# A change to a kernel

A Trainium2 kernel in raw Bass for eight cores. Each change is traced through the code before it is run; then its result is given, and at the end why.

## The inputs

From the reference program:

~~~python
D_MODEL = 1024
BATCH = 1
SEQ = 1024
DEPTH = 1
N_HEADS = 8
HEAD_DIM = 64
ATTN_WIDTH = N_HEADS * HEAD_DIM
IDX_HEADS = 8
IDX_DIM = 64
IDX_SCALE = (IDX_HEADS ** -0.5) * (IDX_DIM ** -0.5)
TOPK_MAX = 256
Q_BLOCK = 128
POOL_WINDOWS = (2, 4, 8, 16)
POOL_GROUPS = len(POOL_WINDOWS)
POOL_WIDTH = 512
POOL_GROUP_WIDTH = POOL_WIDTH // POOL_GROUPS
N_BRANCHES = 2
D_FF = -(-8 * D_MODEL // (3 * 256)) * 256
RMS_EPS = 1e-6
NEG_BIG = -1e30
IN_COLS = (ATTN_WIDTH, HEAD_DIM, HEAD_DIM, IDX_HEADS * IDX_DIM, IDX_DIM, IDX_HEADS,
           POOL_WIDTH, N_BRANCHES * D_MODEL)
D_IN = int(sum(IN_COLS))
IN_SPLITS = [int(c) for c in np.cumsum(IN_COLS)[:-1]]
kernel_name = "hybrid_dsa_pool_gated_block"
_drawn_inputs = setup_inputs
def setup_inputs(seed: int = 0) -> dict:
    key = jax.random.key(seed)
    ks = jax.random.split(key, 16)
    f32 = jnp.float32
    def w(k, shape, fan_in):
        return jax.random.normal(k, shape, f32) * (fan_in ** -0.5)
    def gain(k, shape):
        return 1.0 + 0.02 * jax.random.normal(k, shape, f32)
    L = DEPTH
    return {
        "x": jax.random.normal(ks[0], (BATCH, SEQ, D_MODEL), f32),
        "norm_mix": gain(ks[1], (L, D_MODEL)),
        "w_in": w(ks[2], (L, D_MODEL, D_IN), D_MODEL),
        "q_norm": gain(ks[3], (L, HEAD_DIM)),
        "k_norm": gain(ks[4], (L, HEAD_DIM)),
        "w_pool_group": w(ks[5], (L, POOL_GROUPS, POOL_GROUP_WIDTH, POOL_GROUP_WIDTH), POOL_GROUP_WIDTH),
        "pool_scale": gain(ks[6], (L, POOL_WIDTH)),
        "w_branch_attn": w(ks[7], (L, ATTN_WIDTH, D_MODEL), ATTN_WIDTH),
        "w_branch_pool": w(ks[8], (L, POOL_WIDTH, D_MODEL), POOL_WIDTH),
        "w_out": w(ks[9], (L, D_MODEL, D_MODEL), D_MODEL),
        "norm_ffn": gain(ks[10], (L, D_MODEL)),
        "w_ffn_gate": w(ks[11], (L, D_MODEL, D_FF), D_MODEL),
        "w_ffn_up": w(ks[12], (L, D_MODEL, D_FF), D_MODEL),
        "w_ffn_down": w(ks[13], (L, D_FF, D_MODEL), D_FF),
    }
def setup_inputs(seed=0):
    import zlib
    import numpy as np
    out = dict(_drawn_inputs(seed))
    spreads = {}
    factors = {'q_norm': 8.0, 'k_norm': 8.0, 'pool_scale': 5.833, 'norm_ffn': 4.348}
    for name, (base, spread) in spreads.items():
        noise = np.random.default_rng([zlib.crc32(name.encode()), seed]).standard_normal(out[name].shape)
        drawn = base * np.exp(spread * noise) if base else spread * noise
        out[name] = __import__('jax').numpy.asarray(drawn.astype(out[name].dtype))
    for name, factor in factors.items():
        out[name] = (out[name] * factor).astype(out[name].dtype)
    return out
~~~

## The kernel

This version passes the check below. Parts that the changes do not touch are left out, as marked.

~~~python
from contextlib import ExitStack
import numpy as np
import concourse.bass as bass
from concourse import mybir
F32 = mybir.dt.float32
F32R = mybir.dt.float32r
F16 = mybir.dt.float16
BF16 = mybir.dt.bfloat16
I32 = mybir.dt.int32
U8 = mybir.dt.uint8
ALU = mybir.AluOpType
ACT = mybir.ActivationFunctionType
AX = mybir.AxisListType
CORES = 8
P = 128
S = 1024
D = 1024
KD = D // P
HALF = 512
HD = 64
NH = 8
IH = 8
AW = NH * HD
KA = AW // P
POOL_WINDOWS = (2, 4, 8, 16)
G = len(POOL_WINDOWS)
NT = S // P
F = 2816
FB = 256
NB = F // FB
KEEP = 256
RMS_EPS = 1e-6
IDX_SCALE = (IH ** -0.5) * (HD ** -0.5)
SLOPES = [2.0 ** (-8.0 * (h + 1) / NH) for h in range(NH)]
MASKED = -3.0e38
# ... lines 36 to 39 left out
QUARTER = HALF // 2
ONE_STEP = 1.25 * 2.0 ** -24
K = 4
RUN = P // K
HALO = max(POOL_WINDOWS)
BEFORE = K * HALO
EXT = BEFORE + P
# ... lines 47 to 54 stand in the diff
FIRST_GROUP = 1 + max(u for u, (_, g) in enumerate(UNITS) if g == 0)
OUT_BANKS = (1, 3)
KEY_BANKS = (3, 0)
C_Q, C_K, C_V, C_QI = 0, AW, AW + HD, AW + 2 * HD
C_KI = C_QI + IH * HD
C_WI = C_KI + HD
C_U = C_WI + IH
C_GA = C_U + G * P
C_GP = C_GA + D
UNIT = 2048
EARLY = [f"{name}.{k}" for name in ("qi", "q", "u", "gp1", "gp0", "ga0", "ga1", "bp", "ba") for k in range(2)]
EARLY += [f"wo{j}.{k}" for k in range(2) for j in range(2)]
FFN = ["gu0.0", "gu0.1"]
for _b in range(NB):
    FFN += ([f"gu{_b + 1}.0", f"gu{_b + 1}.1"] if _b + 1 < NB else []) + [f"down{_b}"]
ITEMS = EARLY + FFN
AT = {name: n for n, name in enumerate(ITEMS)}
N_EARLY = len(EARLY)
RING = 11
# ... lines 74 to 76 left out
S_GAIN, S_GAIN2, S_GQ, S_GK, S_PSC, S_POS = 0, KD, 2 * KD, 2 * KD + 1, 2 * KD + 2, 2 * KD + 2 + G
N_SMALL = S_POS + 1
def hybrid_block(nc):
    def given(name, shape):
        return nc.dram_tensor(name, shape, F32, kind="ExternalInput").ap()
    x_tiles = given("x_tiles", [NT, P, KD * P])
    x_halo = given("x_halo", [K * HALO, D])
# ... lines 84 to 90 stand in the diff
    out = nc.dram_tensor("out", [P, D], F32, kind="ExternalOutput").ap()
    with ExitStack() as ctx:
# ... lines 93 to 98 stand in the diff
            return a
        ring_at = place["at"]
        ring = sb("ring", [P, RING, UNIT])
        after_ring = place["at"]
        place["at"] = ring_at
        ring_lo = sb("ring_lo", [P, RING, UNIT], F32R)
        assert place["at"] == after_ring
        ki_hi, ki_lo = sb("ki_hi", [P, S], F32R), sb("ki_lo", [P, S], F32R)
        qi_st = sb("qi_st", [P, IH, P], F32R)
        scores = sb("scores", [P, S])
# ... lines 109 to 113 left out
        high = sb("high", [P, HIGH, UNIT], F32R)
# ... lines 115 to 117 left out
        small = sb("small_sb", [P, N_SMALL])
        gq = sb("gq", [P, 1])
        inv_count = sb("inv_count_sb", [P, G, P])
        w_wi = sb("w_wi_sb", [P, KD, IH])
        w_group = sb("w_group_sb", [P, G, P])
        kv_nat = sb("kv_nat", [P, NT, 2 * HD])
        ki_dup = sb("ki_dup", [P, NT, 2, HD])
        h_at = place["at"]
# ... lines 126 to 132 stand in the diff
        reached = sb("reached", [P, S], U8, 1)
        g_at = place["at"]
        g_pool, g_attn = sb("g_pool", [P, D]), sb("g_attn", [P, D])
        after_g = place["at"]
# ... lines 137 to 144 left out
        own_hi, own_lo = sb("own_hi", [P, KD, P], F32R), sb("own_lo", [P, KD, P], F32R)
        assert place["at"] == after_own
        place["at"] = g_at
        gate_hi1 = sb("gate_hi1", [P, UNIT], F32R)
        assert place["at"] == after_g
        place["at"] = after_own
        ms, rs = sb("ms", [P, NT + 1]), sb("rs", [P, NT + 1])
        ssq2 = sb("ssq2", [P, 1])
        ss_rows, ms_rows, rs_rows = sb("ss_rows", [P, 2]), sb("ms_rows", [P, 2]), sb("rs_rows", [P, 2])
# ... lines 154 to 159 stand in the diff
        signs, still_needed, step = sb("signs", [P, 1]), sb("still_needed", [P, 1]), sb("step", [P, 1])
        kept_from = sb("kept_from", [P, 1])
        negative, threshold = (sb(name, [P, 1], I32) for name in ("negative", "threshold"))
        kss, krs = sb("kss", [P, NT]), sb("krs", [P, NT])
        qss, qrs = sb("qss", [P, NH]), sb("qrs", [P, NH])
        row_max, neg_max = sb("row_max", [P, len(UNITS)]), sb("neg_max", [P, len(UNITS)])
        row_sum, row_inv = sb("row_sum", [P, len(UNITS)]), sb("row_inv", [P, len(UNITS)])
        heads_out = sb("heads_out", [P, 2, HD])
# ... lines 168 to 174 stand in the diff
        place["at"] = shared
        kn = sb("kn", [P, NT, 2, HD])
        relu = sb("relu", [P, len(SCORE_BANKS), HALF])
        q_nat, q_s = sb("q_nat", [P, AW]), sb("q_s", [P, NH, 2, HD])
# ... lines 179 to 183 left out
        place["at"] = max(place["at"], shared + 4 * (2 * S + 2 * NT * HG * P + KA * P + UNIT))
# ... lines 185 to 189 left out
        probs_t = sb("probs_t", [P, HG * 2, NT, P])
# ... lines 191 to 206 left out
        h2_f = sb("h2_f", [P, KD, P])
        h2_hi, h2_lo = sb("h2_hi", [P, KD, P], F32R), sb("h2_lo", [P, KD, P], F32R)
# ... lines 209 to 218 left out
        junk_k = sb("junk_k", [P, NT, HD])
# ... lines 220 to 222 left out
        ps = ctx.enter_context(nc.psum_tensor("ps", [P, 8, HALF], F32))
        def pair(b):
            return ps[:, b:b + 2, :].rearrange("p b n -> p (b n)")
        def turned(u):
            return pair(4) if UNITS[u][0] > 1 else ps[:, 4 + u % 2 if u else 6, :]
        def sums_at(t):
# ... lines 229 to 236 stand in the diff
        weights_used, key_done, sq_done, small_landed = sem("weights_used"), sem("key_done"), sem("sq_done"), sem("small_landed")
        key_landed = [sem(f"key_landed{k}") for k in range(4)]
        rows_landed = [sem(f"rows_landed{j}") for j in range(2)]
        wi_landed, own_landed = sem("wi_landed"), sem("own_landed")
        count_landed, group_landed, y_done, y_stored = sem("count_landed"), sem("group_landed"), sem("y_done"), sem("y_stored")
        set_up, ones_ready, iota_done, ident_ready = sem("set_up"), sem("ones_ready"), sem("iota_done"), sem("ident_ready")
        ms_done, rs_done, rowsq_done = sem("ms_done"), sem("rs_done"), sem("rowsq_done")
        rowscaled_done, rowturn_done = sem("rowscaled_done"), sem("rowturn_done")
        msrows_done, rsrows_done, mark_ready, kv_done = sem("msrows_done"), sem("rsrows_done"), sem("mark_ready"), sem("kv_done")
# ... lines 246 to 252 left out
        kih_done, sqr_done, qih_done = sem("kih_done"), sem("sqr_done"), sem("qih_done")
        is_done, acc_done, relu_done, gq_done = sem("is_done"), sem("acc_done"), sem("relu_done"), sem("gq_done")
# ... lines 255 to 261 left out
        wi_done, qil_done, widx_done, kil_done = sem("wi_done"), sem("qil_done"), sem("widx_done"), sem("kil_done")
        spread_done, bias_done, qk_done, attn_done = sem("spread_done"), sem("bias_done"), sem("qk_done"), sem("attn_done")
        ba_first, merged_done, t2_done, lo_done = sem("ba_first"), sem("merged_done"), sem("t2_done"), sem("lo_done")
        h2l_done, actl_done, y_first, masks_done = sem("h2l_done"), sem("actl_done"), sem("y_first"), sem("masks_done")
# ... lines 266 to 272 stand in the diff
        lastlo_done = sem("lastlo_done")
        lg_done, ri_done, gated_done = sem("lg_done"), sem("ri_done"), sem("gated_done")
        engines = ctx.enter_context(nc.Block())
        def landed(eng, n):
            eng.wait_ge(w_landed[n % RING], 16 * (n // RING + 1))
        def tile_landed(eng, t, quarter):
            if t == 0:
                eng.wait_ge(first_landed[quarter], 16)
            elif quarter == 0:
# ... lines 282 to 284 left out
        def wide(name):
            return chunks(ring[:, AT[name] % RING, :], 4)
        def deep(name):
            return chunks(ring[:, AT[name] % RING, :], 2)
        @engines.sync
        def _(sp):
            def load_tile(t):
                if t >= 4:
                    sp.wait_ge(key_done, t - 3)
                    sp.wait_ge(sq_done, t - 3)
                sp.dma_start(x_t[:, t % 4, :, :], chunks(x_tiles[t], KD)).then_inc(x_landed[t % 4], 16)
            def load_unit(n):
# ... lines 297 to 305 stand in the diff
            load_tile(3)
            sp.dma_start(m_pool[0:K * HALO, :], x_halo).then_inc(rows_landed[1], 16)
            for t in range(4, NT):
# ... lines 309 to 311 left out
            sp.dma_start(w_wi[:], w_wi_in).then_inc(wi_landed, 16)
            load_unit(2)
            load_unit(3)
            sp.dma_start(inv_count[:].rearrange("p g n -> p (g n)"),
                         inv_count_in.broadcast_to([P, G * P])).then_inc(count_landed, 16)
            sp.dma_start(w_group[:], w_group_in).then_inc(group_landed, 16)
            for n in range(4, len(ITEMS)):
                load_unit(n)
                if n == AT["ga1.1"] + RING:
                    sp.wait_ge(weights_used, AT["ga1.1"] + 1)
                    sp.dma_start(x_own[:], x_rows).then_inc(own_landed, 16)
            for j in range(2):
                sp.wait_ge(y_done, j + 1)
                sp.dma_start(out[:, j * HALF:(j + 1) * HALF], y[:, j * HALF:(j + 1) * HALF]).then_inc(y_stored, 16)
            sp.wait_ge(y_stored, 32)
        @engines.gpsimd
        def _(pool):
# ... lines 329 to 331 left out
            pool.iota(key_minus_row[:], [[1, S]], base=0, channel_multiplier=0,
                      allow_small_or_imprecise_dtypes=True).then_inc(iota_done, 1)
# ... lines 334 to 336 left out
            def tile_norm(t):
                pool.wait_ge(ms_done, t + 1)
                pool.tensor_tensor(rs[:, t:t + 1], ms[:, t:t + 1], minus_half[:, 0:1], ALU.pow).then_inc(rs_done, 1)
            def rows_norm(j):
                n = ROW_PARTS[j]
                pool.wait_ge(rowsq_done, j + 1)
                pool.tensor_scalar(ms_rows[0:n, j:j + 1], ss_rows[0:n, j:j + 1], 1.0 / D, RMS_EPS, ALU.mult, ALU.add).then_inc(msrows_done, 1)
                pool.wait_ge(msrows_done, j + 1)
                pool.tensor_tensor(rs_rows[0:n, j:j + 1], ms_rows[0:n, j:j + 1], minus_half[0:n, 0:1], ALU.pow).then_inc(rsrows_done, 1)
            for t in range(NT):
                tile_norm(t)
# ... lines 348 to 353 stand in the diff
            pool.wait_ge(kms_done, 1)
            pool.tensor_tensor(krs[:], kss[:], minus_half[:, 0:NT], ALU.pow).then_inc(krs_done, 1)
            pool.wait_ge(krs_done, 1)
            for o in range(2):
# ... lines 358 to 364 stand in the diff
                landed(pool, AT[SPLIT[n]])
                pool.tensor_copy(gate_hi[n], ring[:, slot, :]).then_inc(gateh_done, 1)
                pool.wait_ge(gateh_done, n + 1)
                pool.tensor_tensor(ring_lo[:, slot, :], ring[:, slot, :], gate_hi[n].bitcast(F32), ALU.subtract).then_inc(gatel_done, 1)
            pool.wait_ge(is_done, len(INDEXED))
            gate_parts(0)
            pool.wait_ge(qnat_done, 2)
            pool.tensor_tensor(q_sq[:].rearrange("p g n -> p (g n)"), q_nat[:], q_nat[:], ALU.mult).then_inc(qsq_done, 1)
            pool.wait_ge(qsq_done, 1)
            heads = chunks(q_sq[:].rearrange("p g n -> p (g n)"), NH)
            width = HD // 2
            while width > 1:
                pool.tensor_tensor(heads[:, :, 0:width], heads[:, :, 0:width], heads[:, :, width:2 * width], ALU.add).then_inc(qsum_done, 1)
                pool.wait_ge(qsum_done, HD.bit_length() - width.bit_length())
                width //= 2
            pool.tensor_tensor(qss[:], heads[:, :, 0], heads[:, :, 1], ALU.add).then_inc(qsum_done, 1)
            pool.wait_ge(qsum_done, HD.bit_length() - 1)
            pool.tensor_scalar(qss[:], qss[:], 1.0 / HD, RMS_EPS, ALU.mult, ALU.add).then_inc(qms_done, 1)
# ... lines 383 to 385 left out
            for o in range(2):
                pool.tensor_tensor(q_s[:, :, o, :], chunks(q_nat[:], NH), qrs[:].unsqueeze(2).broadcast_to([P, NH, HD]),
                                   ALU.mult).then_inc(qs_done, 1)
# ... lines 389 to 391 left out
            for g, w in enumerate(POOL_WINDOWS):
                pool.wait_ge(upad_done, 2 * (g + 1))
                src, d, k, at = u_pad[:, g], 1, 0, HALO - w
                while d < w:
                    pool.tensor_tensor(win[k][:, :, at + 2 * d - 1:], src[:, :, at + 2 * d - 1:],
                                       src[:, :, at + d - 1:HALO + RUN - d], ALU.add).then_inc(win_done, 1)
# ... lines 398 to 400 left out
                pool.tensor_tensor(src[:, :, HALO:], src[:, :, HALO:], chunks(inv_count[:, g, :], K),
                                   ALU.mult).then_inc(win_done, 1)
                sums += 1
                pool.wait_ge(win_done, sums)
                pool.tensor_tensor(chunks(pooled[:, g, :], K), src[:, :, HALO:], u_pad[:, g, :, HALO:],
                                   ALU.subtract).then_inc(pooled_done, 1)
                pool.wait_ge(pooled_done, g + 1)
            for half in range(2):
# ... lines 409 to 411 left out
                pool.tensor_tensor(k_lo[:, cols], k_f[:, cols], k_hi[:, cols].bitcast(F32), ALU.subtract).then_inc(kl_done, 1)
# ... lines 413 to 415 left out
            pool.tensor_tensor(q_st[HD:P], q_f[HD:P], q_st[HD:P].bitcast(F32), ALU.subtract).then_inc(ql_done, 1)
            def output_parts(n):
# ... lines 418 to 421 left out
                pool.tensor_tensor(ring_lo[:, slot, :], ring[:, slot, :], wo_hi[n].bitcast(F32), ALU.subtract).then_inc(wol_done, 1)
# ... lines 423 to 429 left out
            for j in range(2):
                cols = slice(j * HALF, (j + 1) * HALF)
                pool.wait_ge(bpool_done, j + 1)
                pool.tensor_tensor(m_pool[:, cols], m_pool[:, cols], g_pool[:, cols], ALU.mult).then_inc(mpool_done, 1)
# ... lines 434 to 437 left out
            pool.tensor_tensor(rs[:, NT:NT + 1], ms[:, NT:NT + 1], minus_half[:, 0:1], ALU.pow).then_inc(rs2_done, 1)
            f = len(FFN) - 1
            slot, part = (N_EARLY + f) % RING, slice(0, UNIT // 2)
            pool.wait_ge(hi_done, f + 1)
            pool.tensor_tensor(ring_lo[:, slot, part], ring[:, slot, part], high[:, (f + 2) % HIGH, part].bitcast(F32),
                               ALU.subtract).then_inc(lastlo_done, 1)
        @engines.scalar
        def _(act):
            def key_out(t):
                act.wait_ge(key_done, t + 1)
                act.wait_ge(rs_done, t + 1)
                src, norm = ps[:, 4 + t % 4, :], rs[:, t:t + 1]
                act.activation(kv_nat[:, t, :], src[:, 0:2 * HD], ACT.Copy, scale=norm).then_inc(kv_done, 1)
# ... lines 451 to 454 left out
            def index_keys(half):
                act.wait_ge(kit_done, 4 * (half + 1))
                act.activation(ki_hi[:, half * HALF:(half + 1) * HALF], ps[:, 2 + half, :], ACT.Copy).then_inc(kih_done, 1)
            for j in range(4):
                act.dma_start(x_t[:, 0, 2 * j:2 * j + 2, :], chunks(x_tiles[0], KD)[:, 2 * j:2 * j + 2]).then_inc(first_landed[j], 16)
# ... lines 460 to 478 left out
            def index_queries(b):
                act.wait_ge(qi_made, b + 1) if b < IH // 2 - 1 else used(act, "qi.1")
                for o in range(2):
                    rows = slice(o * HD, (o + 1) * HD)
                    act.activation(qi_st[rows, 2 * b + o, :], ps[rows, QI_BANKS[b], 0:P], ACT.Copy).then_inc(qih_done, 1)
# ... lines 484 to 487 left out
            for i in range(len(INDEXED)):
                if i in QUERIES_AT:
                    index_queries(QUERIES_AT[i])
                act.wait_ge(is_done, i + 1)
                if i >= len(SCORE_BANKS):
                    act.wait_ge(acc_done, i - len(SCORE_BANKS) + 1)
                act.activation(relu[:, i % len(SCORE_BANKS), :], ps[:, SCORE_BANKS[i % len(SCORE_BANKS)], :],
                               ACT.Relu).then_inc(relu_done, 1)
            def keys_high(half, cols):
                act.wait_ge(kt_done, half + 1)
                act.activation(k_hi[:, half * HALF + cols.start:half * HALF + cols.stop], ps[:, KEY_BANKS[half], cols], ACT.Copy,
                               scale=small[:, S_GK:S_GK + 1]).then_inc(kh_done, 1)
            def keys_full(half, cols):
                act.activation(k_f[:, half * HALF + cols.start:half * HALF + cols.stop], ps[:, KEY_BANKS[half], cols], ACT.Copy,
                               scale=small[:, S_GK:S_GK + 1]).then_inc(kf_done, 1)
# ... lines 503 to 516 left out
            def pad_rows(g):
                act.wait_ge(u_first, 1) if g < 2 else used(act, "u.1")
                act.activation(u_pad[:, g, :, HALO:], chunks(padded(g)[:, BEFORE:], K), ACT.Copy).then_inc(upad_done, 1)
# ... lines 520 to 524 left out
            def queries_high(half):
                act.wait_ge(qt_done, 1)
                act.wait_ge(gq_done, 1)
                heads, src = queries(half)
                act.activation(q_st[:, :, heads, :], src, ACT.Copy, scale=gq[:]).then_inc(qh_done, 1)
            def queries_full(half):
                heads, src = queries(half)
                act.activation(q_f[HD:P, :, heads, :], src[HD:P], ACT.Copy, scale=gq[HD:P, :]).then_inc(qf_done, 1)
# ... lines 533 to 537 left out
            def pool_map(g):
                act.wait_ge(group_done, 1)
                act.activation(pool_t[:, g, :], ps[:, 2, g * P:(g + 1) * P], ACT.Copy,
                               scale=small[:, S_PSC + g:S_PSC + g + 1]).then_inc(pt_done, 1)
# ... lines 542 to 566 left out
            act.wait_ge(kept_done, 2)
# ... lines 568 to 573 left out
            def branch_pool(j):
                act.wait_ge(bp_first, 1) if j == 0 else used(act, "bp.1")
                act.activation(m_pool[:, j * HALF:(j + 1) * HALF], ps[:, 6 + j, :], ACT.Copy).then_inc(bpool_done, 1)
# ... lines 577 to 582 left out
            def probs_out(u):
# ... lines 584 to 587 left out
                act.activation(probs_t[:, u % 4, 0:n, :], chunks(turned(u)[:, 0:n * P], n), ACT.Copy).then_inc(probst_done, 1)
# ... lines 589 to 606 left out
            for j in range(2):
                act.wait_ge(mt_done, j + 1)
                act.activation(merged_hi[:, 4 * j:4 * j + 4, :], chunks(ps[:, 2 * j, :], 4), ACT.Copy).then_inc(mergedt_done, 1)
# ... lines 610 to 617 left out
            act.activation(ms[:, NT:NT + 1], ssq2[:], ACT.Copy, scale=1.0 / D, bias=RMS_EPS).then_inc(ms2_done, 1)
            act.activation(warm[:], ones[:, 0:1], ACT.Silu)
            rounded = HIGH
            for b in range(NB):
# ... lines 622 to 626 left out
                act.activation(silu[:, b % 2, :], ps[:, 2 + b % 2, 0:FB], ACT.Silu, scale=rs[:, NT:NT + 1]).then_inc(silu_done, 1)
# ... lines 628 to 633 left out
                act.activation(act_hi[:, b % 2, :, :], chunks(ps[:, 4 + b % 2, 0:2 * P], 2), ACT.Copy).then_inc(acth_done, 1)
# ... lines 635 to 639 left out
        def _(pe):
# ... lines 641 to 704 left out
            def turn_rows(j):
# ... lines 706 to 708 left out
                for c in range(KD):
                    dst = ps[:, 3, c * n:(c + 1) * n] if j else ps[:, 1 + c // 4, (c % 4) * P:(c % 4 + 1) * P]
# ... lines 711 to 738 left out
            pe.wait_ge(ms_done, NT)
            def index_queries(b):
                if b == 1:
                    pe.wait_ge(kv_done, 3 * (NT - 1))
                if b == 2:
                    pe.wait_ge(kil_done, 1)
                last = narrow("qi", ps[:, QI_BANKS[b], 0:P], slice(b * P, (b + 1) * P), own, b == IH // 2 - 1)
                if b < IH // 2 - 1:
                    last.then_inc(qi_made, 1)
            index_queries(0)
            turn_index_key(NT - 3)
            turn_index_key(NT - 2)
            pe.wait_ge(wi_landed, 16)
            for c in range(KD):
                last = nc.tensor.matmul(ps[:, 1, 0:IH], own(c), w_wi[:, c, :], start=c == 0, stop=c == KD - 1)
            last.then_inc(wi_done, 1)
            turn_index_key(NT - 1)
# ... lines 756 to 761 left out
                    last.then_inc(kt_done, 1)
            pe.wait_ge(kv_done, 3 * NT)
            for i, (h, half) in enumerate(INDEXED):
# ... lines 765 to 781 stand in the diff
            turn_keys()
            for g in range(G):
                at = BEFORE - K * POOL_WINDOWS[g]
                last = narrow("u", ps[:, 7 - g // 2, (g % 2) * EXT + at:(g % 2 + 1) * EXT], slice(g * P, (g + 1) * P),
# ... lines 786 to 814 left out
            def distances(u):
                pe.wait_ge(bias_done, 1 if keys_of(u) <= HALF else 2)
# ... lines 817 to 840 left out
            def turn_heads(u):
                pe.wait_ge(scaled_done, u + 1)
                nc.tensor.transpose(ps[0:HD, 6 + u % 2, P:2 * P], heads_out[:, u % 2, :], ident[:]).then_inc(turned_done, 1)
# ... lines 844 to 883 left out
            branch("ba", OUT_BANKS[0], 0, attn_chunk, slice(2, 4)).then_inc(ba_first, 1)
            branch("ba", OUT_BANKS[1], 1, attn_chunk, slice(2, 4))
            def turn_merged(j):
                pe.wait_ge(merged_done, j + 1)
                turn(ps[:, 2 * j, :], merged[:, j * HALF:(j + 1) * HALF], 4).then_inc(mt_done, 1)
            def output(j, k, between=None):
# ... lines 890 to 894 left out
                dst = ps[:, 4 + j, :]
                for c in range(4):
                    if c == 2 and between is not None:
                        turn_x2(between)
                    nc.tensor.matmul(dst, merged_hi[:, 4 * k + c, :], hi[:, c, :], start=k == 0 and c == 0, stop=False)
                    nc.tensor.matmul(dst, merged_hi[:, 4 * k + c, :], lo[:, c, :], start=False, stop=False)
                pe.wait_ge(mergedl_done, k + 1)
                for c in range(4):
                    last = nc.tensor.matmul(dst, merged_lo[:, 4 * k + c, :], hi[:, c, :], start=False, stop=k == 1 and c == 3)
                last.then_inc(weights_used, 1)
            def turn_x2(j):
                pe.wait_ge(x2_done, j + 1)
                turn(ps[:, j, :], x_own[:, j * HALF:(j + 1) * HALF], 4).then_inc(t2_done, 1)
# ... lines 908 to 913 left out
            def three(dst, s_hi, s_lo, m_hi, m_lo, first, last):
                nc.tensor.matmul(dst, s_hi, m_hi, start=first, stop=False)
                nc.tensor.matmul(dst, s_hi, m_lo, start=False, stop=False)
                return nc.tensor.matmul(dst, s_lo, m_hi, start=False, stop=last)
# ... lines 918 to 924 stand in the diff
            def gate_up(b, k):
                if b >= 2 and k == 0:
                    pe.wait_ge(act_done, b - 1)
# ... lines 928 to 930 left out
                dst = ps[:, 2 + b % 2, :]
                for c in range(4):
                    if b == k == 0 and c == 2:
                        turn_x2(1)
                    nc.tensor.matmul(dst, h2_hi[:, 4 * k + c, :], hi[:, c, :], start=k == 0 and c == 0, stop=False)
                    nc.tensor.matmul(dst, h2_hi[:, 4 * k + c, :], lo[:, c, :], start=False, stop=False)
                if b == 0:
                    pe.wait_ge(h2l_done, k + 1)
                for c in range(4):
                    last = nc.tensor.matmul(dst, h2_lo[:, 4 * k + c, :], hi[:, c, :], start=False, stop=k == 1 and c == 3)
# ... lines 941 to 947 left out
            def down(b, halves=(0, 1)):
                hi, lo = parts(f"down{b}", 2)
                pe.wait_ge(acth_done, b + 1)
# ... lines 951 to 956 stand in the diff
                    if j == 0 and b == NB - 1:
                        last.then_inc(y_first, 1)
                if 1 in halves:
# ... lines 960 to 962 left out
            for b in range(NB):
                if b + 1 < NB:
                    gate_up(b + 1, 0)
                turn_act(b)
                if b + 1 < NB:
                    gate_up(b + 1, 1)
                if b == NB - 1:
                    down(b - 1, (1,))
                down(b, (0,) if b == NB - 2 else (0, 1))
        @engines.vector
        def _(dve):
            def minus(dst, a, b):
# ... lines 975 to 991 stand in the diff
            for t in range(NT):
                dve.wait_ge(sq_done, t + 1)
                if t >= 2:
# ... lines 995 to 1000 stand in the diff
                    nc.vector.tensor_scalar(row_tiles[j][0:n, :], row_tiles[j][0:n, :], rs_rows[0:n, j:j + 1], None,
                                            ALU.mult).then_inc(rowscaled_done, 1)
                if t >= 1:
                    mean(t - 1)
                if t == 5:
                    dve.wait_ge(rowturn_done, 1)
                    for half in range(2):
                        part = slice(4 * half, 4 * half + 4)
                        nc.vector.tensor_tensor(h_t[:, part, BEFORE:], chunks(ps[:, 1 + half, :], 4), gain(S_GAIN + 4 * half, 4, P),
                                                ALU.mult).then_inc(ht_done, 1)
                if t == 6:
                    dve.wait_ge(rowturn_done, 2)
                    nc.vector.tensor_tensor(h_t[:, :, 0:BEFORE], chunks(ps[:, 3, :], KD), gain(S_GAIN, KD, K * HALO),
                                            ALU.mult).then_inc(ht_done, 1)
            mean(NT - 1)
            dve.wait_ge(masks_done, 2)
            nc.vector.scalar_tensor_tensor(key_minus_row[:], scores[:], PENALTY / MASKED, key_minus_row[:], ALU.mult,
                                           ALU.add).then_inc(masks_done, 1)
            dve.wait_ge(ident_ready, 1)
            for h in range(NH):
                nc.vector.tensor_scalar(spread[:, :, h, :], chunks(ident[:], K), SLOPES[h], None, ALU.mult).then_inc(spread_done, 1)
            def index_keys(half):
                cols = slice(half * HALF, (half + 1) * HALF)
                dve.wait_ge(kih_done, half + 1)
                minus(ki_lo[:, cols], ps[:, 2 + half, :], ki_hi[:, cols].bitcast(F32)).then_inc(kil_done, 1)
            def index_queries(b):
                for o in range(2):
                    rows, other = slice(o * HD, (o + 1) * HD), slice((1 - o) * HD, (2 - o) * HD)
                    dve.wait_ge(qih_done, 2 * b + o + 1)
                    minus(qi_st[other, 2 * b + o, :], ps[rows, QI_BANKS[b], 0:P],
                          qi_st[rows, 2 * b + o, :].bitcast(F32)).then_inc(qil_done, 1)
            index_keys(0)
# ... lines 1033 to 1057 stand in the diff
            nc.vector.tensor_scalar(threshold[:], negative[:], 1 << TOP_BIT, None, ALU.bitwise_xor).then_inc(threshold_done, 1)
            dve.wait_ge(mark_ready, 1)
            for n, b in enumerate(range(TOP_BIT, -1, -1), 1):
                dve.wait_ge(threshold_done, n)
                count_reached(threshold[:].bitcast(F32), ALU.is_ge, counts, n + 1, slice(0, SPLIT_COLS),
                              (S - SPLIT_COLS - 2 * KEEP) / 2)
                dve.wait_ge(signs_counted, n)
                nc.vector.tensor_scalar(flip_mark, signs[:], 0.5, counts[:], ALU.mult, ALU.is_gt).then_inc(flips_done, 1)
# ... lines 1066 to 1070 left out
            count_reached(threshold[:].bitcast(F32), ALU.is_gt, above, TOP_BIT + 3)
            dve.wait_ge(step_done, 1)
            nc.vector.scalar_tensor_tensor(kept_from[:], above[:], float(KEEP), step[:], ALU.is_ge, ALU.mult).then_inc(kept_done, 1)
            dve.wait_ge(kept_done, 1)
            nc.vector.tensor_tensor(kept_from[:], threshold[:].bitcast(F32), kept_from[:], ALU.add).then_inc(kept_done, 1)
            dve.wait_ge(kept_done, 2)
            nc.vector.tensor_scalar(equal[:], scores[:], kept_from[:], None, ALU.is_equal).then_inc(select_step, 1)
            dve.wait_ge(select_step, 1)
            nc.vector.tensor_tensor_scan(rank[:], equal[:], equal[:], 0.0, ALU.add, ALU.max).then_inc(select_step, 1)
            dve.wait_ge(select_step, 2)
            dve.wait_ge(needed_done, 1)
            nc.vector.scalar_tensor_tensor(above[:], rank[:, S - 1:S], 0.5, still_needed[:], ALU.mult, ALU.add).then_inc(select_step, 1)
            dve.wait_ge(select_step, 3)
            for half in range(2):
                cols = slice(half * HALF, (half + 1) * HALF)
                nc.vector.scalar_tensor_tensor(rank[:, cols], rank[:, cols], above[:], sign_out[:, cols], ALU.is_gt,
                                               ALU.add).then_inc(select_step, 1)
# ... lines 1088 to 1090 left out
            def row_maximum(u):
# ... lines 1092 to 1094 left out
                nc.vector.tensor_scalar(neg_max[:, u:u + 1], row_max[:, u:u + 1], -1.0, None, ALU.mult).then_inc(nm_done, 1)
# ... lines 1096 to 1098 left out
            def scaled(u):
                dve.wait_ge(pv_done, u + 1)
                dve.wait_ge(ri_done, u + 1)
                nc.vector.tensor_scalar(heads_out[:, u % 2, :], ps[:, 6 + u % 2, 0:HD], row_inv[:, u:u + 1], None,
                                        ALU.mult).then_inc(scaled_done, 1)
# ... lines 1104 to 1123 left out
            def remainder(f, cols=slice(0, UNIT)):
                slot = (N_EARLY + f) % RING
                dve.wait_ge(hi_done, f + 1)
                minus(ring_lo[:, slot, cols], ring[:, slot, cols], high[:, (f + 2) % HIGH, cols].bitcast(F32)).then_inc(lo_done, 1)
            remainder(0)
            def merged_low(j):
                part = slice(4 * j, 4 * j + 4)
                dve.wait_ge(mergedt_done, j + 1)
                minus(merged_lo[:, part, :], chunks(ps[:, 2 * j, :], 4), merged_hi[:, part, :].bitcast(F32)).then_inc(mergedl_done, 1)
            dve.wait_ge(gattn_done, 3)
            for j in range(2):
                cols = slice(j * HALF, (j + 1) * HALF)
                dve.wait_ge(ba_first, 1) if j == 0 else used(dve, "ba.1")
                nc.vector.tensor_tensor(merged[:, cols], ps[:, OUT_BANKS[j], :], g_attn[:, cols], ALU.mult).then_inc(gated_done, 1)
                dve.wait_ge(gated_done, j + 1)
                dve.wait_ge(mpool_done, j + 1)
                nc.vector.tensor_tensor(merged[:, cols], merged[:, cols], m_pool[:, cols], ALU.add).then_inc(merged_done, 1)
# ... lines 1141 to 1146 left out
            def with_residual(j):
                cols = slice(j * HALF, (j + 1) * HALF)
                used(dve, f"wo{j}.1")
                nc.vector.tensor_tensor(x_own[:, cols], ps[:, 4 + j, :], x_own[:, cols], ALU.add).then_inc(x2_done, 1)
            def h2_full(j):
                dve.wait_ge(t2_done, j + 1)
                nc.vector.tensor_tensor(h2_f[:, 4 * j:4 * j + 4, :], chunks(ps[:, j, :], 4), gain(S_GAIN2 + 4 * j, 4, P),
                                        ALU.mult).then_inc(h2f_done, 1)
            def h2_low(j):
                part = slice(4 * j, 4 * j + 4)
                dve.wait_ge(h2h_done, j + 1)
                minus(h2_lo[:, part, :], h2_f[:, part, :], h2_hi[:, part, :].bitcast(F32)).then_inc(h2l_done, 1)
# ... lines 1159 to 1164 left out
            remainder(3)
            taken = HIGH
            dve.wait_ge(rs2_done, 1)
            for b in range(NB):
                if b == NB - 1:
                    remainder(len(FFN) - 1, slice(UNIT // 2, 3 * UNIT // 4))
                dve.wait_ge(silu_done, b + 1)
                if b >= 2:
                    dve.wait_ge(actturn_done, b - 1)
                nc.vector.scalar_tensor_tensor(act_nat[:, b % 2, :], ps[:, 2 + b % 2, FB:2 * FB], rs[:, NT:NT + 1],
                                               silu[:, b % 2, :], ALU.mult, ALU.mult).then_inc(act_done, 1)
# ... lines 1176 to 1188 stand in the diff
                        taken += 1
            for j in range(2):
                cols = slice(j * HALF, (j + 1) * HALF)
                dve.wait_ge(y_first, 1) if j == 0 else used(dve, FFN[-1])
                nc.vector.tensor_tensor(y[:, cols], ps[:, 6 + j, :], x_own[:, cols], ALU.add).then_inc(y_done, 1)
def chunked(w):
    return np.ascontiguousarray(w.reshape(-1, P, w.shape[1]).transpose(1, 0, 2))
def kernel(x, norm_mix, w_in, q_norm, k_norm, w_pool_group, pool_scale, w_branch_attn, w_branch_pool, w_out,
# ... lines 1197 to 1199 left out
    rows = np.asarray(x)[0]
    w = np.asarray(w_in)[0]
    gate, up, down = np.asarray(w_ffn_gate)[0], np.asarray(w_ffn_up)[0], np.asarray(w_ffn_down)[0]
    cols = {"qi": w[:, C_QI:C_QI + IH * HD], "q": w[:, C_Q:C_Q + AW], "u": w[:, C_U:C_U + G * P],
            "bp": np.asarray(w_branch_pool)[0], "ba": np.asarray(w_branch_attn)[0]}
    for j in range(2):
        cols[f"gp{j}"] = w[:, C_GP + j * HALF:C_GP + (j + 1) * HALF]
        cols[f"ga{j}"] = w[:, C_GA + j * HALF:C_GA + (j + 1) * HALF]
        cols[f"wo{j}"] = np.asarray(w_out)[0][:, j * HALF:(j + 1) * HALF]
    for b in range(NB):
        cols[f"gu{b}"] = np.concatenate([gate[:, b * FB:(b + 1) * FB], up[:, b * FB:(b + 1) * FB]], axis=1)
    units = {f"down{b}": chunked(down[b * FB:(b + 1) * FB]).reshape(P, UNIT) for b in range(NB)}
    for name, a in cols.items():
        for k in range(2):
            n = a.shape[0] // 2
# ... lines 1215 to 1221 stand in the diff
    }
    padded = np.concatenate([np.zeros((HALO, D), rows.dtype), rows])
    twice = [np.concatenate([np.asarray(a)[0]] * 2).reshape(P, 1) for a in (q_norm, k_norm)]
    in_maps, owns = [], []
    for core in range(CORES):
        starts = [k * (S // K) + core * RUN for k in range(K)]
        own = np.concatenate([np.arange(at, at + RUN) for at in starts])
        halos = np.concatenate([padded[[at + j for at in starts]] for j in range(HALO)])
        owns.append(own)
        counts = [1.0 / np.minimum(own + 1, width) for width in POOL_WINDOWS]
        in_maps.append(dict(
            shared,
            x_halo=np.ascontiguousarray(halos),
            x_rows=np.ascontiguousarray(rows[own]),
            inv_count=np.concatenate(counts).astype(np.float32).reshape(1, G * P),
            small=np.ascontiguousarray(np.concatenate(
                [np.asarray(norm_mix)[0].reshape(KD, P).T, np.asarray(norm_ffn)[0].reshape(KD, P).T, twice[0], twice[1],
                 np.asarray(pool_scale)[0].reshape(G, P).T, own.astype(np.float32).reshape(P, 1)], axis=1))))
# ... lines 1240 to 1246 left out
~~~

## The check

Each version is built for the chip and then run in the instruction-level simulator with its race detector on. The run must end, and the outputs must be finite and agree with the reference within bounds. A version can fail by a data race, a semaphore race, a deadlock, NaN or inf, wrong values, a read of memory that it has not written, or a refusal by the build. The simulator fills memory that was never written with NaN and refuses most reads of bytes that still belong to an earlier tile.

## Change 1, to the kernel above

~~~diff
--- before.py
+++ after.py
@@ -47,8 +47,9 @@
 ROW_PARTS = (P, BEFORE)
 QI_BANKS = (0, 6, 2, 7)
 SCORE_BANKS = (4, 5, 1, 0)
-INDEXED = [(h, half) for b in range(IH // 2) for half in range(2) for h in (2 * b, 2 * b + 1)]
-QUERIES_AT = {4 * b - 2: b for b in range(1, IH // 2)}
+INDEXED = [item for b in range(IH // 2) for item in ((2 * b, 0), (2 * b + 1, 0), (2 * b, 1))]
+QUERIES_AT = {3 * b - 1: b for b in range(1, IH // 2)}
+LATE = P // 2
 HG = 2
 HPG = NH // HG
 UNITS = [(1, 0), (3, 0), (2, 0), (0, 0), (3, 1), (2, 1), (1, 1), (0, 1)]
@@ -84,7 +85,7 @@
     x_rows = given("x_rows", [P, D])
     small_in = given("small", [P, N_SMALL])
     inv_count_in = given("inv_count", [1, G * P])
-    w_key_in = given("w_key", [P, KD, 3 * HD])
+    w_key_in = given("w_key", [P, KD + KD * 3 * HD])
     w_wi_in = given("w_wi", [P, KD, IH])
     w_group_in = given("w_group", [P, G, P])
     w_ring = given("w_ring", [len(ITEMS), P, UNIT])
@@ -93,6 +94,8 @@
         def sem(name):
             return ctx.enter_context(nc.semaphore(name))
         place = {"at": (nc.sbuf_base + 63) // 64 * 64}
+        def chunks(ap, n):
+            return ap.rearrange("p (c n) -> p c n", c=n)
         def sb(name, shape, dt=F32, size=4):
             a = nc.alloc_sbuf_tensor_at(name, shape, dt, offset=place["at"])
             place["at"] += (size * int(np.prod(shape[1:])) + 31) // 32 * 32
@@ -126,7 +129,12 @@
         h_t = sb("h_t", [P, KD, EXT])
         key_minus_row = sb("key_minus_row", [P, S])
         after_h = place["at"]
+        bias_at = place["at"]
         bias = sb("bias", [P, S], F32R)
+        after_bias = place["at"]
+        place["at"] = bias_at
+        late_sums = sb("late_sums", [P, HALF])
+        place["at"] = after_bias
         match_at = place["at"]
         equal, rank = sb("equal", [P, S], F16, 2), sb("rank", [P, S], F16, 2)
         after_match = place["at"]
@@ -154,6 +162,7 @@
         row_tiles = (x_own, m_pool)
         minus_half = sb("minus_half", [P, NH])
         w_idx = sb("w_idx", [P, IH])
+        w_late = sb("w_late", [P, IH // 2])
         flip_word = sb("flip_word", [P, 1], I32)
         flip_mark = flip_word[:].bitcast(U8)[:, 1:2]
         counts, above = sb("counts", [P, 1]), sb("above", [P, 1])
@@ -168,7 +177,8 @@
         warm = sb("warm", [P, 1])
         shared = place["at"]
         x_t = sb("x_t", [P, 4, KD, P])
-        w_key = sb("w_key_sb", [P, KD, 3 * HD])
+        w_key_all = sb("w_key_sb", [P, KD + KD * 3 * HD])
+        w_key = chunks(w_key_all[:, KD:], KD)
         x_sq = sb("x_sq", [P, 2, KD * P])
         x_sqr = sb("x_sqr", [P, 2, P])
         key_end = place["at"]
@@ -229,8 +239,6 @@
             return ps[:, 4 + t % 4, 3 * HD:3 * HD + 1] if t < NT - 1 else ps[:, 0, 0:1]
         def keys_of(u):
             return 2 * P * (UNITS[u][0] + 1)
-        def chunks(ap, n):
-            return ap.rearrange("p (c n) -> p c n", c=n)
         w_landed = [sem(f"w_landed{k}") for k in range(RING)]
         x_landed = [sem(f"x_landed{k}") for k in range(4)]
         first_landed = [sem(f"first_landed{k}") for k in range(4)]
@@ -266,7 +274,7 @@
         counted, flips_done, threshold_done, select_step = sem("counted"), sem("flips_done"), sem("threshold_done"), sem("select_step")
         signs_counted = sem("signs_counted")
         signs_done, needed_done, step_done = sem("signs_done"), sem("needed_done"), sem("step_done")
-        kept_done, qi_made = sem("kept_done"), sem("qi_made")
+        kept_done, qi_made, late_ready = sem("kept_done"), sem("qi_made"), sem("late_ready")
         scaled_done, turned_done, woh_done, wol_done, mergedl_done = sem("scaled_done"), sem("turned_done"), sem("woh_done"), sem("wol_done"), sem("mergedl_done")
         ownhi_done, ownlo_done = sem("ownhi_done"), sem("ownlo_done")
         gateh_done, gatel_done = sem("gateh_done"), sem("gatel_done")
@@ -297,9 +305,10 @@
                 if n >= RING:
                     sp.wait_ge(weights_used, n - RING + 1)
                 sp.dma_start(ring[:, n % RING, :], w_ring[n]).then_inc(w_landed[n % RING], 16)
+            for j in range(4):
+                part = slice(KD + 6 * j * HD if j else 0, KD + 6 * (j + 1) * HD)
+                sp.dma_start(w_key_all[:, part], w_key_in[:, part]).then_inc(key_landed[j], 16)
             sp.dma_start(small[:], small_in).then_inc(small_landed, 16)
-            for j in range(4):
-                sp.dma_start(w_key[:, 2 * j:2 * j + 2], w_key_in[:, 2 * j:2 * j + 2]).then_inc(key_landed[j], 16)
             load_tile(1)
             load_tile(2)
             sp.dma_start(x_own[:], x_rows).then_inc(rows_landed[0], 16)
@@ -348,6 +357,9 @@
                 if t < 2:
                     rows_norm(t)
             pool.memset(flip_word[:], 1 << (MARK - 1)).then_inc(mark_ready, 1)
+            pool.memset(late_sums[0:LATE, :], 0.0).then_inc(late_ready, 1)
+            pool.wait_ge(masks_done, 2)
+            pool.tensor_copy(late_sums[LATE:, :], scores[LATE:, HALF:]).then_inc(late_ready, 1)
             pool.wait_ge(kv_done, 3 * NT)
             pool.wait_ge(key_done, NT)
             pool.tensor_scalar(kss[:], kss[:], 1.0 / HD, RMS_EPS, ALU.mult, ALU.add).then_inc(kms_done, 1)
@@ -358,7 +370,7 @@
                 pool.tensor_tensor(kn[:, :, o, :], kv_nat[:, :, 0:HD], krs[:].unsqueeze(2).broadcast_to([P, NT, HD]),
                                    ALU.mult).then_inc(kn_done, 1)
             pool.wait_ge(ownhi_done, 1)
-            pool.wait_ge(acc_done, len(INDEXED))
+            pool.wait_ge(acc_done, len(INDEXED) + 1)
             pool.tensor_tensor(own_lo[:], h_t[:, :, BEFORE:], own_hi[:].bitcast(F32), ALU.subtract).then_inc(ownlo_done, 1)
             def gate_parts(n):
                 slot = AT[SPLIT[n]] % RING
@@ -765,17 +777,18 @@
                 if i in QUERIES_AT:
                     index_queries(QUERIES_AT[i])
                 if i == 2:
-                    pe.wait_ge(widx_done, 1)
-                pe.wait_ge(qih_done, h + 1)
-                pe.wait_ge(qil_done, h + 1)
+                    pe.wait_ge(widx_done, 3)
+                pe.wait_ge(qih_done, h + half + 1)
+                pe.wait_ge(qil_done, h + half + 1)
                 pe.wait_ge(kih_done, half + 1)
                 pe.wait_ge(kil_done, half + 1)
                 if i >= len(SCORE_BANKS):
                     pe.wait_ge(relu_done, i - len(SCORE_BANKS) + 1)
                 cols = slice(half * HALF, (half + 1) * HALF)
                 dst = ps[:, SCORE_BANKS[i % len(SCORE_BANKS)], :]
-                nc.tensor.matmul(dst, qi_st[:, h, :], ki_hi[:, cols], start=True, stop=False)
-                nc.tensor.matmul(dst, qi_st[:, h, :], ki_lo[:, cols], start=False, stop=True).then_inc(is_done, 1)
+                rows = qi_st[:, h:h + 2, LATE:] if half else qi_st[:, h, :]
+                nc.tensor.matmul(dst, rows, ki_hi[:, cols], start=True, stop=False)
+                nc.tensor.matmul(dst, rows, ki_lo[:, cols], start=False, stop=True).then_inc(is_done, 1)
             pe.wait_ge(qil_done, IH)
             streamed("q", ps[:, 2, :], own)
             pe.wait_ge(relu_done, len(INDEXED))
@@ -918,7 +931,7 @@
             def parts(name, n):
                 f = AT[name] - N_EARLY
                 pe.wait_ge(hi_done, f + 1)
-                pe.wait_ge(lo_done, f + 1 if f < len(FFN) - 1 else f + 2)
+                pe.wait_ge(lo_done, f + 1)
                 if f == len(FFN) - 1:
                     pe.wait_ge(lastlo_done, 1)
                 return chunks(high[:, (f + 2) % HIGH, :], n), chunks(ring_lo[:, AT[name] % RING, :], n)
@@ -951,6 +964,8 @@
                 pe.wait_ge(actl_done, b + 1)
                 for j in halves:
                     cols = slice(j * HALF, (j + 1) * HALF)
+                    if j and b == NB - 1:
+                        pe.wait_ge(lo_done, len(FFN) + 1)
                     for c in range(2):
                         last = three(ps[:, 6 + j, :], act_hi[:, b % 2, c, :], act_lo[:, b % 2, c, :], hi[:, c, cols],
                                      lo[:, c, cols], b == 0 and c == 0, b == NB - 1 and c == 1)
@@ -975,17 +990,19 @@
                 return nc.vector.tensor_tensor(dst, a, b, ALU.subtract)
             def gain(at, c, n):
                 return small[:, at:at + c].unsqueeze(2).broadcast_to([P, c, n])
-            dve.wait_ge(small_landed, 16)
-            nc.vector.tensor_scalar(gq[:], small[:, S_GQ:S_GQ + 1], HD ** -0.5, None, ALU.mult).then_inc(gq_done, 1)
-            dve.wait_ge(iota_done, 1)
-            nc.vector.tensor_scalar(key_minus_row[:], key_minus_row[:], small[:, S_POS:S_POS + 1], None,
-                                    ALU.subtract).then_inc(masks_done, 1)
-            dve.wait_ge(masks_done, 1)
-            nc.vector.tensor_scalar(scores[:], key_minus_row[:], 0.0, MASKED, ALU.is_gt, ALU.mult).then_inc(masks_done, 1)
             for j in range(4):
                 dve.wait_ge(key_landed[j], 16)
-                nc.vector.tensor_tensor(w_key[:, 2 * j:2 * j + 2], w_key[:, 2 * j:2 * j + 2], gain(S_GAIN + 2 * j, 2, 3 * HD),
+                nc.vector.tensor_tensor(w_key[:, 2 * j:2 * j + 2], w_key[:, 2 * j:2 * j + 2],
+                                        w_key_all[:, 2 * j:2 * j + 2].unsqueeze(2).broadcast_to([P, 2, 3 * HD]),
                                         ALU.mult).then_inc(wkg_done, 1)
+            def masks():
+                dve.wait_ge(small_landed, 16)
+                nc.vector.tensor_scalar(gq[:], small[:, S_GQ:S_GQ + 1], HD ** -0.5, None, ALU.mult).then_inc(gq_done, 1)
+                dve.wait_ge(iota_done, 1)
+                nc.vector.tensor_scalar(key_minus_row[:], key_minus_row[:], small[:, S_POS:S_POS + 1], None,
+                                        ALU.subtract).then_inc(masks_done, 1)
+                dve.wait_ge(masks_done, 1)
+                nc.vector.tensor_scalar(scores[:], key_minus_row[:], 0.0, MASKED, ALU.is_gt, ALU.mult).then_inc(masks_done, 1)
             def mean(t):
                 dve.wait_ge(ssq_done, t + 1)
                 nc.vector.tensor_scalar(ms[:, t:t + 1], sums_at(t), 1.0 / D, RMS_EPS, ALU.mult, ALU.add).then_inc(ms_done, 1)
@@ -995,6 +1012,8 @@
                     dve.wait_ge(ssq_done, t - 1)
                 nc.vector.tensor_reduce(x_sqr[:, t % 2, :], chunks(x_sq[:, t % 2, :], KD).rearrange("p c n -> p n c"),
                                         AX.X, ALU.add).then_inc(sqr_done, 1)
+                if t == 0:
+                    masks()
                 if t in (3, 4):
                     j, n = t - 3, ROW_PARTS[t - 3]
                     dve.wait_ge(rsrows_done, j + 1)
@@ -1033,25 +1052,33 @@
             index_queries(0)
             dve.wait_ge(wi_done, 1)
             nc.vector.tensor_scalar(w_idx[:], ps[:, 1, 0:IH], IDX_SCALE, None, ALU.mult).then_inc(widx_done, 1)
+            for o in range(2):
+                nc.vector.tensor_scalar(w_late[o * LATE:(o + 1) * LATE, :],
+                                        ps[LATE:, 1, 0:IH].rearrange("p (b o) -> p o b", o=2)[:, o], IDX_SCALE, None,
+                                        ALU.mult).then_inc(widx_done, 1)
             index_keys(1)
-            dve.wait_ge(widx_done, 1)
+            dve.wait_ge(widx_done, 3)
             dve.wait_ge(masks_done, 3)
             summed = [0, 0]
             for i, (h, half) in enumerate(INDEXED):
                 if i in QUERIES_AT:
                     index_queries(QUERIES_AT[i])
-                cols = slice(half * HALF, (half + 1) * HALF)
                 dve.wait_ge(relu_done, i + 1)
                 if summed[half]:
                     dve.wait_ge(acc_done, summed[half])
-                nc.vector.scalar_tensor_tensor(scores[:, cols], relu[:, i % len(SCORE_BANKS), :], w_idx[:, h:h + 1], scores[:, cols],
+                elif half:
+                    dve.wait_ge(late_ready, 2)
+                into, weight = (late_sums[:], w_late[:, h // 2:h // 2 + 1]) if half else (scores[:, 0:HALF], w_idx[:, h:h + 1])
+                nc.vector.scalar_tensor_tensor(into, relu[:, i % len(SCORE_BANKS), :], weight, into,
                                                ALU.mult, ALU.add).then_inc(acc_done, 1)
                 summed[half] = i + 1
+            dve.wait_ge(acc_done, len(INDEXED))
+            nc.vector.tensor_tensor(scores[LATE:, HALF:], late_sums[LATE:, :], late_sums[0:LATE, :], ALU.add).then_inc(acc_done, 1)
             def count_reached(value, compare, into, n, cols=slice(0, S), first=0.0):
                 nc.vector.tensor_scalar(reached[:, cols], scores[:, cols], value, first, compare, ALU.add,
                                         accum_out=into[:]).then_inc(counted, 1)
                 dve.wait_ge(counted, n)
-            dve.wait_ge(acc_done, len(INDEXED))
+            dve.wait_ge(acc_done, len(INDEXED) + 1)
             count_reached(0.0, ALU.is_ge, counts, 1)
             nc.vector.tensor_scalar(negative[:], counts[:], float(KEEP), -1.0, ALU.is_lt, ALU.mult).then_inc(flips_done, 1)
             dve.wait_ge(flips_done, 1)
@@ -1176,13 +1203,13 @@
                 if taken < len(FFN) - 1:
                     remainder(taken)
                     taken += 1
-                if b == NB - 1:
-                    remainder(len(FFN) - 1, slice(3 * UNIT // 4, UNIT))
                 dve.wait_ge(acth_done, b + 1)
                 if b >= 2:
                     used(dve, f"down{b - 2}")
                 minus(act_lo[:, b % 2, :, :], chunks(ps[:, 4 + b % 2, 0:2 * P], 2),
                       act_hi[:, b % 2, :, :].bitcast(F32)).then_inc(actl_done, 1)
+                if b == NB - 1:
+                    remainder(len(FFN) - 1, slice(3 * UNIT // 4, UNIT))
                 for _ in range(2):
                     if taken < len(FFN) - 1:
                         remainder(taken)
@@ -1215,7 +1242,9 @@
             units[f"{name}.{k}"] = chunked(a[k * n:(k + 1) * n]).reshape(P, UNIT)
     shared = {
         "x_tiles": np.stack([chunked(rows[t * P:(t + 1) * P].T).reshape(P, KD * P) for t in range(NT)]),
-        "w_key": chunked(np.concatenate([w[:, C_K:C_K + 2 * HD], w[:, C_KI:C_KI + HD]], axis=1)),
+        "w_key": np.concatenate(
+            [np.asarray(norm_mix)[0].reshape(KD, P).T,
+             chunked(np.concatenate([w[:, C_K:C_K + 2 * HD], w[:, C_KI:C_KI + HD]], axis=1)).reshape(P, -1)], axis=1),
         "w_wi": chunked(w[:, C_WI:C_WI + IH]),
         "w_group": np.ascontiguousarray(np.asarray(w_pool_group)[0].transpose(1, 0, 2)),
         "w_ring": np.stack([units[name] for name in ITEMS]),
~~~

### Trace

1. The diff, hunk by hunk.
- INDEXED becomes 12 items: per b, (2b,0), (2b+1,0), (2b,1). QUERIES_AT becomes {2:1, 5:2, 8:3}. LATE = 64.
- w_key_in gains KD leading columns, and `chunks` is defined earlier.
- `late_sums` [128,512] is laid over `bias`, and `w_late` [128,4] is new.
- `w_key` becomes a view of `w_key_all` past KD columns.
- A semaphore `late_ready` is added.
- SP loads the key weights before `small`.
- Pool fills late_sums, and its own_lo wait becomes acc_done 13.
- PE waits widx_done 3 and uses a two-head stationary for half 1. `parts` waits lo_done f+1, and `down` waits lo_done len(FFN)+1 at j=1 of the last block.
- DVE scales w_key from the packed gains, moves the masks into t==0, writes w_late, accumulates into late_sums, and adds its two partition halves at the end. The last remainder quarter moves after act_lo.
- The host packs norm_mix in front of w_key.

2. Is the late half algebraically right? Row p has position (p//32)*256 + core*32 + p%32. Rows 0..63 lie below 512, so keys 512 and up stay masked for them. Rows 64..127 need both heads. `rows = qi_st[:, h:h+2, LATE:]` is [128,2,64], which is 128 stationary columns. PSUM partitions 0..63 receive head h for rows 64..127, and partitions 64..127 receive head h+1. Weights: with o=0, w_late[0:64, b] takes column 2b of ps[64:]; with o=1, w_late[64:128, b] takes 2b+1. `w_late[:, h // 2:h // 2 + 1]` matches. The mapping holds.

3. Score schedule, run by hand. PE i=0 (0,0) uses bank 4 and i=1 (1,0) uses bank 5. At i=2 (0,1), index_queries(1) goes first, then widx_done 3, then qih_done 0+1+1=2, kil_done 2, bank 1. The widx wait covers all three DVE reads of bank 1. At i=3 (2,0), PE waits qih_done 3 and qil_done 3, bank 0; bank 0 still held query pair 0, whose DVE reads end at qil_done 2, so this is closed.
Is there a cycle? DVE runs index_queries(1) at its i=2, after accumulating items 0 and 1, whose relus need only PE items 0 and 1. ACT runs its index_queries(1) before relu 2, and qi_made 2 is issued by PE before item 2. Middle trip i=6, (4,0): PE waits qih_done 5, supplied by ACT at i=5, whose PE matmuls are issued at PE i=5. Last, i=11 (6,1): qih_done 8, supplied at i=8. ACT waits acc_done 8, which DVE reaches after item 7. Nothing circles.

4. late_sums before its first read. `pool.memset(late_sums[0:LATE, :], 0.0)` raises late_ready to 1; `pool.wait_ge(masks_done, 2)` and the copy of `scores[LATE:, HALF:]` raise it to 2. DVE's first half-1 item is i=2 with summed[1]=0, so `dve.wait_ge(late_ready, 2)` runs. Later ones (5, 8, 11) wait for acc_done 3, 6, 9. While Pool copies, DVE can write only scores[:, 0:512], which is disjoint. The later bias writers are in left-out lines; the printed selection all follows acc_done 13. Every late_sums byte has a writer ordered before it is read.

5. Masks and small. The gain multiplication now reads `w_key_all[:, 2 * j:2 * j + 2]`, loaded by piece 0 (columns 0 to KD+384), and DVE waits key_landed[0] first. Pieces 1..3 start at 8+384j and meet end to end, with 8+1536 as the last column. The host concatenates [P,8] and [P,1536], so the shapes agree. The t=5 and t=6 uses of `gain` follow masks() at t=0, which waits small_landed. Does ACT's keys_high still have small? Pool passes masks_done 2 before it makes krs, and PE passes ms_done 8 before turning anything later, so the order survives. Pool's own tile norms before that wait need DVE's means, and DVE's masks need only iota_done, issued before them on Pool.

6. The last down block. FFN remainder f raises lo_done to f+1; the last unit's quarter [1024,1536) makes len(FFN), and [1536,2048) makes len(FFN)+1. Through `chunks(…, 2)`, j=0 of chunk 1 reads the first quarter and j=1 the second. Chunk 0 belongs to Pool under lastlo_done. The wait at j=1 stands before its matmuls, and DVE's moved remainder has no wait on those matmuls. Closed by `pe.wait_ge(lo_done, len(FFN) + 1)`.

7. Space. w_late adds 32 bytes, w_key_all adds 32 bytes in the overlaid region, and late_sums (2048 bytes) lies inside bias (4096). The growth is tiny and the total cannot be formed from the printed lines.

8. Legality of each new operand.
- w_late: input ps[64:] in PSUM, output at partition 0 or 64, a single tensor input, immediate scalar. No pair of inputs to compare.
- The two Pool operations start at partitions 0 and 64 and touch SBUF only.
- The accumulation takes relu, w_late or w_idx, and late_sums or scores, all starting at partition 0.
- The w_key multiplication has both inputs at partition 0.
- The final one is `nc.vector.tensor_tensor(scores[LATE:, HALF:], late_sums[LATE:, :], late_sums[0:LATE, :], ALU.add)`. Input 0 starts at partition 64, quadrant 2; input 1 starts at partition 0, quadrant 0. Both are SBUF tensors: late_sums comes from `sb`, not from `ps`.

9. Does anything make that pair acceptable? The Trainium skill's VectorE page says the compiler back end compares the start partitions of the SBUF inputs of a `tensor_tensor` and refuses the instruction with NCC_IBIR297 when they differ. The surrounding `dve.wait_ge(acc_done, len(INDEXED))` orders data, but start partitions are static and no wait alters them. The same page also describes a possible hang with an exposed later instruction; here `dve.wait_ge(acc_done, len(INDEXED) + 1)` follows directly, so that danger would be closed. The contrast with the existing cross-half subtraction is plain: `minus(qi_st[other, …], ps[rows, …], qi_st[rows, …]…)` has one PSUM input and one SBUF input, and moves only its output across the halves. The new add has two SBUF inputs 64 partitions apart.

10. Weighing. The schedule, counts, values and first writes of steps 2 to 6 all close. One fault remains: the combining add has SBUF inputs starting at partitions 64 and 0. It is static, independent of any schedule, and would be met before anything runs. The forecast is that the build refuses the kernel. The remaining doubt is whether the check's build applies that back-end rule; if it does not, the printed lines point to a correct result.

Verdict before the run: the build refuses it (chance of passing: 10 in 100).

### Result

The version was refused by the build.

~~~text
AssertionError: matmul: the stationary operand (lhsT) lowers to [[1024, 128], [128, 2], [1, 64]], which must be a [K, M] pattern with exactly one free dimension (got 3 dims including the partition dim); slice or rearrange lhsT so its free dims merge (the compiler back end: "RHS AP can only have one free dimension")
  line 1270, in kernel: hybrid_block(nc)
  line 651, in hybrid_block: @engines.tensor
  line 790, in _: nc.tensor.matmul(dst, rows, ki_hi[:, cols], start=True, stop=False)
~~~

## Trying a fix

The message rejects the matmul whose stationary operand is `rows`. The change made it `qi_st[:, h:h + 2, LATE:]`. One row of `qi_st` is 8 * 128 = 1024 elements, so the pattern is [1024, 128], then [128, 2] for the heads, then [1, 64] for columns 64 to 127. The head step 128 exceeds the run of 64, so the free dimensions cannot merge. Step 2 counted 128 columns and missed this. The repair must put both late parts side by side; the second 2048 bytes under `bias` fit four such pairs, copied by DVE once `qil_done` covers both heads. A per-head matmul would need outputs starting at partition 64. Step 9 also names the final add from partitions 64 and 0; copying the low half into `scores[LATE:, HALF:]` first avoids that pair.

~~~diff
--- before.py
+++ after.py
@@ -135,4 +135,6 @@
         place["at"] = bias_at
         late_sums = sb("late_sums", [P, HALF])
+        qi_late = sb("qi_late", [P, IH // 2, P], F32R)
+        assert place["at"] == after_bias
         place["at"] = after_bias
         match_at = place["at"]
@@ -276,4 +278,5 @@
         signs_done, needed_done, step_done = sem("signs_done"), sem("needed_done"), sem("step_done")
         kept_done, qi_made, late_ready = sem("kept_done"), sem("qi_made"), sem("late_ready")
+        qlate_done = sem("qlate_done")
         scaled_done, turned_done, woh_done, wol_done, mergedl_done = sem("scaled_done"), sem("turned_done"), sem("woh_done"), sem("wol_done"), sem("mergedl_done")
         ownhi_done, ownlo_done = sem("ownhi_done"), sem("ownlo_done")
@@ -787,5 +790,7 @@
                 cols = slice(half * HALF, (half + 1) * HALF)
                 dst = ps[:, SCORE_BANKS[i % len(SCORE_BANKS)], :]
-                rows = qi_st[:, h:h + 2, LATE:] if half else qi_st[:, h, :]
+                if half:
+                    pe.wait_ge(qlate_done, h // 2 + 1)
+                rows = qi_late[:, h // 2, :] if half else qi_st[:, h, :]
                 nc.tensor.matmul(dst, rows, ki_hi[:, cols], start=True, stop=False)
                 nc.tensor.matmul(dst, rows, ki_lo[:, cols], start=False, stop=True).then_inc(is_done, 1)
@@ -1049,4 +1054,7 @@
                     minus(qi_st[other, 2 * b + o, :], ps[rows, QI_BANKS[b], 0:P],
                           qi_st[rows, 2 * b + o, :].bitcast(F32)).then_inc(qil_done, 1)
+                dve.wait_ge(qil_done, 2 * b + 2)
+                nc.vector.tensor_copy(chunks(qi_late[:, b, :], 2),
+                                      qi_st[:, 2 * b:2 * b + 2, LATE:].bitcast(F32)).then_inc(qlate_done, 1)
             index_keys(0)
             index_queries(0)
@@ -1074,5 +1082,7 @@
                 summed[half] = i + 1
             dve.wait_ge(acc_done, len(INDEXED))
-            nc.vector.tensor_tensor(scores[LATE:, HALF:], late_sums[LATE:, :], late_sums[0:LATE, :], ALU.add).then_inc(acc_done, 1)
+            nc.vector.tensor_copy(scores[LATE:, HALF:], late_sums[0:LATE, :]).then_inc(late_ready, 1)
+            dve.wait_ge(late_ready, 3)
+            nc.vector.tensor_tensor(scores[LATE:, HALF:], late_sums[LATE:, :], scores[LATE:, HALF:], ALU.add).then_inc(acc_done, 1)
             def count_reached(value, compare, into, n, cols=slice(0, S), first=0.0):
                 nc.vector.tensor_scalar(reached[:, cols], scores[:, cols], value, first, compare, ALU.add,
~~~

`qi_late[:, h // 2, :]` has one free dimension of 128 columns, and `qlate_done` orders each copy before its matmuls. The copy waits only for values DVE already awaits, so no cycle appears. The last matmul precedes `acc_done` 12, hence likely every write of `bias`. The final add now has both inputs at partition 64. Space is unchanged; one semaphore is added. Left-out overlays of `bias` and left-out waits on `acc_done` remain the main risk. Chance of passing: 77 in 100.

The patched version failed with a data race.

~~~text
RaceCondition: Serialization hazard (Pool instruction with Q7 core 4 reading SBUF partitions 64-79 then Pool instruction with Q7 core 0 reading SBUF partitions 64-79): the earlier instruction is Pool instruction #22 and engine Pool is only synchronized with Pool instructions through #19 when the current instruction issues; two Q7 cores both reading, or both writing, the same 16 SBUF partitions at the same time can corrupt data and hang the Pool engine (seen on trn2 hardware). Make the Pool engine wait for the earlier instruction's completion before it issues the current one.
Earlier instruction:
I-311 :  PL TensorTensor wait:S[ms_done]>=8 out=[dt.float32@rs_86_set+7:[[9, 128], [1, 1]]] in=[dt.float32@ms_85_set+7:[[9, 128], [1, 1]], dt.float32@minus_half_91_set:[[8, 128], [1, 1]]] op=AluOpType.pow  update:S[rs_done]++1
Current instruction:
[cut]
~~~

### A second try, on top of the first

The first fault is gone: the matmul builds, and the run now meets a hazard that the refusal hid. Earlier instruction #22 is the `pow` of `tile_norm(7)`, 128 partitions from 0, so Q7 core 4 reads partitions 64-79. The current one is cut; by the order of the code it is likely the change's `tensor_copy` of `scores[LATE:, HALF:]`. Its operand starts at 64, so core 0 reads 64-79. `masks_done` 2 comes at t = 0 and says nothing of #22; Pool is known finished only through #19. The `flip_word` memset before that copy and the `kss` operation after it span all cores and carry the same slip. Starting the copy at partition 0 keeps every core on its own partitions and cures all three. The zeroing of rows 0 to 63 must then follow, after the copy's count.

~~~diff
--- before.py
+++ after.py
@@ -361,7 +361,8 @@
                     rows_norm(t)
             pool.memset(flip_word[:], 1 << (MARK - 1)).then_inc(mark_ready, 1)
+            pool.wait_ge(masks_done, 2)
+            pool.tensor_copy(late_sums[:], scores[:, HALF:]).then_inc(late_ready, 1)
+            pool.wait_ge(late_ready, 1)
             pool.memset(late_sums[0:LATE, :], 0.0).then_inc(late_ready, 1)
-            pool.wait_ge(masks_done, 2)
-            pool.tensor_copy(late_sums[LATE:, :], scores[LATE:, HALF:]).then_inc(late_ready, 1)
             pool.wait_ge(kv_done, 3 * NT)
             pool.wait_ge(key_done, NT)
~~~

Core 4 alone now touches partitions 64-79 in the norm, mark, copy and `kss` operations, and the memset from partition 0 keeps cores 0 to 3 in place. `late_ready` still ends at 2 before DVE's first late sum, and the combining steps follow that wait, so nothing overwrites the scores being copied. No cycle or space is added. Left-out overlays of `bias` and ordering not yet reached by the detector remain as risks. Chance of passing: 78 in 100.

The patched version passed the check.

The run confirms the patched version as a whole; it was not run on a chip. The contiguous `qi_late` and the core-aligned copy cure both reported faults. The changed final add was not tested alone. The second patch gives up zeroing before `masks_done` 2; by the same count of cores, waits for `rs_done` 8 and `mark_ready` before the old copy and `late_ready` 2 after it should also do, but this was not run. The report's current instruction is cut; the second patch, which changes only that copy and the order of the zeroing, bears out that it was the copy. The first try's "waits only for values DVE already awaits" is false: `qil_done` is a new wait there, on DVE's own earlier instructions. That no write of `bias` comes before the last use of `late_sums` and `qi_late` cannot be read from the printed code; it rests on left-out lines and on the run.

## Why change 1 failed

The deciding rule, one free dimension for the stationary operand, comes from the message, which quotes the compiler back end. Before the change `qi_st[:, h, :]` met it: one head, contiguous.

The second fault's rule comes from the race report: Q7 cores count from the operand's start partition, so Pool instructions with different starts need a completion wait or an explicit drain between them where two cores read, or both write, the same 16 partitions. Before the change, this stretch of Pool's code had no copy starting at partition 64.

On a chip. The build refuses this version, so no program exists and nothing reaches a chip.

The trace in hindsight. The forecast of a refused build was right, but its cause was wrong: steps 8 to 10 blamed the final `tensor_tensor`, and the build stopped at the matmul. The refusal is no evidence about that add.
Step 2 reached "[128,2,64], which is 128 stationary columns" without asking whether two free dims are legal; step 8's list also omits this operand. Step 8 notes that the Pool operations start at partitions 0 and 64, but not which Q7 core then serves partitions 64-79.
Step 5, "DVE's masks need only iota_done": `masks()` also waits for `small_landed` and `masks_done`.
Step 10, "One fault remains: the combining add": the matmul operand and the Pool hazard were the reported faults, so "the printed lines point to a correct result" is false too.

To carry over. When a matmul's stationary operand becomes a slice across two dims, write out its step and count pairs and check that the free dims merge into one. When a Pool operand starts past partition 0, count its Q7 cores from there and compare them with the Pool instructions before and after.
